# A change to a kernel

A Trainium2 kernel in raw Bass. Each change is traced through the code before it is run; then its result is given, and at the end why.

## The inputs

From the reference program:

~~~python
D_MODEL = 1024
BATCH = 1
SEQ = 256
DEPTH = 2
CHUNK = 64
Q_BLOCK = 128
HEAD_DIM = 64
N_HEADS_TOTAL = D_MODEL // HEAD_DIM
N_HEADS_B = N_HEADS_TOTAL // 4
N_HEADS_A = (N_HEADS_TOTAL - N_HEADS_B) // 2
N_HEADS_C = N_HEADS_TOTAL - N_HEADS_A - N_HEADS_B
DIFF_QK_DIM = HEAD_DIM // 2
DIFF_V_DIM = HEAD_DIM
WIDTH_A = N_HEADS_A * HEAD_DIM
WIDTH_B = N_HEADS_B * DIFF_V_DIM
WIDTH_C = N_HEADS_C * HEAD_DIM
B_QK_WIDTH = N_HEADS_B * 2 * DIFF_QK_DIM
D_MIX = WIDTH_A + WIDTH_B + WIDTH_C
IN_COLS = 3 * WIDTH_A + 2 * B_QK_WIDTH + WIDTH_B + 3 * WIDTH_C
LEFT_CHUNKS = 8
BAND = (LEFT_CHUNKS + 1) * CHUNK
REL_CLIP = 128
D_FF = 2816
NORM_EPS = 1e-6
NEG_INF = -1e30
FFN_RESIDUAL_WEIGHT = 0.5
MEM_LEN = 256
NSA_HEADS = 8
NSA_GROUPS = 2
NSA_HEAD_DIM = 64
CMP_BLOCK = 32
CMP_STRIDE = 16
CMP_HIDDEN = 4 * NSA_HEAD_DIM
SEL_BLOCK = 64
N_SEL = 16
WINDOW = 512
NSA_QBLOCK = 64
FORCE_SCORE = 1e4
GLA_HEADS = 4
GLA_HEAD_DK = 64
GLA_HEAD_DV = 128
GLA_RANK = 16
GLA_TAU = 16.0
def setup_inputs(seed=0):
    out = dict(first_inputs(seed))
    for name, value in second_inputs(seed + 1).items():
        if name != "x":
            out[name + "_2"] = value
    return out
def setup_inputs(seed=0):
    import zlib
    import numpy as np
    out = dict(_drawn_inputs(seed))
    spreads = {}
    factors = {'diff_lambda_q1': 3.687,
     'diff_lambda_k1': 8.0,
     'mem_2': 2.956,
     'ln_mix_2': 8.0,
     'b_merge_2': 8.0,
     'nsa_q_norm_2': 8.0,
     'nsa_k_norm_2': 8.0,
     'cmp_pe_2': 30.772,
     'gla_b_gate_2': 8.0,
     'gla_norm_2': 8.0,
     'mem_norm_2': 8.0,
     'mem_w_kv_2': 2.824,
     'mem_q_norm_2': 8.0,
     'mem_k_norm_2': 8.0,
     'ln_mlp_2': 5.934}
    for name, (base, spread) in spreads.items():
        noise = np.random.default_rng([zlib.crc32(name.encode()), seed]).standard_normal(out[name].shape)
        drawn = base * np.exp(spread * noise) if base else spread * noise
        out[name] = jnp.asarray(drawn.astype(out[name].dtype))
    for name, factor in factors.items():
        out[name] = (out[name] * factor).astype(out[name].dtype)
    return out
~~~

## The kernel

This version passes the check below. Parts that the changes do not touch are left out, as marked.

~~~python
import math
from contextlib import ExitStack
import numpy as np
import concourse.bass as bass
from concourse import mybir
F32 = mybir.dt.float32
F32R = mybir.dt.float32r
I32 = mybir.dt.int32
ALU = mybir.AluOpType
ACT = mybir.ActivationFunctionType
AX = mybir.AxisListType
P = 128
S = 256
MT = S // P
D = 1024
KD = D // P
L = 2
# ... lines 18 to 34 left out
PIECES = L * (PIECES1 + PIECES2)
STREAM = PIECES + RING
assert PIECES1 % RING == 0 and PIECES2 % RING == 0
LEVELS = (128, 64, 32, 16, 8, 4, 2, 1)
class At:
    def __init__(self, sem, value):
        self.sem, self.value = sem, value
class Queue:
    def __init__(self, engine, sem):
        self.engine, self.sem = engine, sem
        self.n, self.seen = 0, {}
    def after(self, *steps):
        for step in steps:
            if isinstance(step, At):
                self.engine.wait_ge(step.sem, step.value)
                continue
            queue, n = step
            if self.seen.get(id(queue), 0) < n:
                self.engine.wait_ge(queue.sem, n)
                self.seen[id(queue)] = n
        return self.engine
    def step(self, instruction):
        instruction.then_inc(self.sem, 1)
        self.n += 1
        return (self, self.n)
    def restart(self):
        self.n, self.seen = 0, {}
def build(nc, T):
    with ExitStack() as stack:
        build_in(nc, T, stack)
def build_in(nc, T, stack):
    def sb(name, shape, dtype=F32):
        return stack.enter_context(nc.sbuf_tensor(name, list(shape), dtype))
    def sem(name):
        return stack.enter_context(nc.semaphore(name))
    pe, dve, act, pool, sp = nc.tensor, nc.vector, nc.scalar, nc.gpsimd, nc.sync
    three = [pe.engine, act.engine, dve.engine]
# ... lines 72 to 80 left out
    memkv = sb("memkv", [P, MT, 1024])
# ... lines 82 to 85 left out
    special = sb("special", [P, 5888])
    extra = sb("extra", [P, 2048])
    small = sb("small", [P, 512])
    psum = stack.enter_context(nc.psum_tensor("psum", [P, 8, 512], F32))
    ident = consts[:, 0:128]
    tri = consts[:, 128:256]
    ones = consts[:, 256:384]
    strict = consts[:, 512:640]
    causal = consts[:, 640:896]
    cmp_table = consts[:, 896:928].rearrange("p (m n) -> p m n", m=MT)
    cmp_valid = consts[:, 928:960].rearrange("p (m n) -> p m n", m=MT)
    own_values = consts[:, 960:968]
    own_keys = consts[0:32, 968:970]
    inv_freq = consts[:, 976:984]
    f32 = lambda a: a.bitcast(F32)
    s_landed = [sem(f"s_landed{i}") for i in range(RING)]
    s_hi = sem("s_hi")
    s_lo = sem("s_lo")
# ... lines 104 to 110 stand in the diff
    s_prod = sem("s_prod")
    s_turn = sem("s_turn")
    s_ahi = sem("s_ahi")
    s_alo = sem("s_alo")
# ... lines 115 to 121 stand in the diff
        for slot in range(RING):
            sp.wait_ge(s_lo, turn * RING + slot + 1)
            sp.dma_start(raw[:, slot, :], T["stream"][(turn + 1) * RING + slot]).then_inc(s_landed[slot], 16)
    with pool.Fori(0, STREAM // RING) as turn:
        for slot in range(RING):
            pool.wait_ge(s_hi, turn * RING + slot + 1)
            pool.tensor_tensor(lo[:, slot, :], raw[:, slot, :], f32(hi[:, slot, :]),
                               ALU.subtract).then_inc(s_lo, 1)
    def round_piece(first, c):
        slot = c % RING
        act.wait_ge(s_landed[slot], first * (16 // RING) + 16 * (c // RING + 1))
        act.activation(hi[:, slot, :], raw[:, slot, :], ACT.Copy).then_inc(s_hi, 1)
    def next_piece(first, c):
        act.wait_ge(s_used, first + c + 1)
# ... lines 136 to 142 left out
    def strip(first, c, a_hi, a_lo, bank, between=None, parts=None):
        for j in range(4):
            slot = next_piece(first, c + j)
            PE.after(*(parts[j:j + 1] if parts else ()))
# ... lines 147 to 180 left out
                after_first(PE.step(last))
                for i in range(1, n_kt):
                    act.wait_ge(s_used, first + c + i + 1)
                    round_piece(first, c + i + AHEAD)
        return At(s_used, first + (c + n_kt + 1))
    def exp_and_ln():
        act.preload_act_table_set("natural_log_exp_and_others")
    def rsqrt(v, t, y, *ready):
        s = AC.step(AC.after(*ready).activation(t, v, ACT.Ln))
        s = AC.step(AC.after(s).activation(y, t, ACT.Exp, scale=-0.5))
        s = VE.step(VE.after(s, *ready).tensor_tensor(t, y, y, ALU.mult))
        s = VE.step(VE.after(s).tensor_tensor(t, t, v, ALU.mult))
        s = VE.step(VE.after(s).tensor_scalar(t, t, -0.5, 1.5, ALU.mult, ALU.add))
        return VE.step(VE.after(s).tensor_tensor(y, y, t, ALU.mult))
# ... lines 195 to 201 stand in the diff
        ss, t, y = cells
        for m in range(MT):
            s = AC.step(AC.after(*ready).activation(scratch[:, m, :], src[:, m, :], ACT.Square,
                                                    accum_out=ss[:, m:m + 1]))
        s = VE.step(VE.after(s).tensor_scalar(ss, ss, 1.0 / D, EPS, ALU.mult, ALU.add))
        return rsqrt(ss, t, y, s)
    def to_features(src, gain, out_hi, out_lo, banks, done):
        parts, turned = [], {}
        for m in range(MT):
            for pair, bank in enumerate(banks):
                pe_ = PE.after(*done[m])
                for i in range(2):
                    k = 2 * pair + i
                    t = pe_.transpose(psum[:, bank, i * S + m * P:i * S + m * P + P], src[:, m, k * P:k * P + P],
                                      ident)
                turned[pair] = PE.step(t) if m else None
        for pair, bank in enumerate(banks):
            kts = [(2 * pair + i, psum[:, bank, i * S:i * S + S]) for i in range(2)]
            for k, part in kts:
                a = AC.step(AC.after(turned[pair]).activation(out_hi[:, k, :], part, ACT.Copy,
                                                              scale=1.0 if gain is None else gain[:, k:k + 1]))
            for k, part in kts:
                b = VE.step(VE.after(a).scalar_tensor_tensor(out_lo[:, k, :], part,
                                                             1.0 if gain is None else gain[:, k:k + 1],
                                                             f32(out_hi[:, k, :]), ALU.mult, ALU.subtract))
            parts.append(b)
        return parts
    def add_norm(gain, bank, m, *ready):
# ... lines 230 to 234 left out
        VE.step(VE.after(s).tensor_scalar(v, ss, 1.0 / D, EPS, ALU.mult, ALU.add))
# ... lines 236 to 238 left out
        return VE.step(VE.after(s).scalar_tensor_tensor(x[:, m, :], work_post[:, m, :], y, x[:, m, :], ALU.mult,
                                                        ALU.add))
    def add_plain(bank, m, *ready):
        f = psum[:, bank + 2 * m:bank + 2 * m + 2, :].rearrange("p a b -> p (a b)")
        return VE.step(VE.after(*ready).tensor_tensor(x[:, m, :], x[:, m, :], f, ALU.add))
    def feed_forward(first, c, strips, gated, strips_before, parts, scale, finish):
# ... lines 245 to 249 left out
        def project(base, c, n, parts=None):
            pe.wait_ge(s_prod, n + 1)
            done = strip(base, c, h_hi, h_lo, 0, parts=parts)
            for q in (act, dve):
                q.wait_ge(done.sem, done.value)
# ... lines 255 to 289 left out
        project(first, c, n0, parts)
# ... lines 291 to 296 left out
        whole = left // per_turn
        if whole:
            with nc.Fori(0, whole, engines=three) as i:
# ... lines 300 to 323 left out
    def pipeline(units):
        states = [None] * len(units)
        def do(part, i):
            if 0 <= i < len(units) and units[i][part]:
                states[i] = units[i][part](i % 2, states[i])
# ... lines 329 to 335 left out
    stat = [[cell(8) for _ in range(6)] for _ in range(2)]
    def softmax_parts(slot, products, ready, tables, segments, row_tiles=False, scales=False):
# ... lines 338 to 345 left out
        for i, ((col, width), table) in enumerate(zip(segments, tables)):
# ... lines 347 to 351 left out
            else:
                a = VE.step(dve.tensor_tensor_reduce(prob[:, w], psum[:, bank, w], table, 1.0, HUGE, ALU.add, ALU.min,
# ... lines 354 to 406 left out
                s = AC.step(AC.after(end, *ready).activation(dst[:, m, :], src, ACT.Copy, scale=y[:, m:m + 1]))
            else:
                s = VE.step(VE.after(end, *ready).tensor_scalar(dst[:, m, :], src, y[:, m:m + 1], None, ALU.mult))
        return s
    def load(target, source, s=None, **how):
        act.dma_start(target, source, **how).then_inc(s or s_par, 16)
        loads[0] += not s
    loads = [0]
    x_cells = (cell(2), cell(2), cell(2))
    scale = x_cells[2]
    f_cells = (cell(2), cell(2), cell(2), cell(2))
    eps = cell(1)
    work_sq = big[:, 2048:4096].rearrange("p (m d) -> p m d", m=MT)
# ... lines 420 to 433 stand in the diff
    def end_layer():
        nc.multi_engine_barrier(three)
        for one in layer_sems:
            act.sem_clear(one)
        start_counts()
        nc.multi_engine_barrier(three)
        for queue in (PE, AC, VE):
            queue.restart()
        for reads in (score_read, prob_read, pt_read):
# ... lines 443 to 458 stand in the diff
    lam_t = special[:, 1280:1312]
    ob = special[:, 1536:2048]
    ob2 = special[:, 2048:2560]
    lb = [special[:, 2560 + 384 * i:2944 + 384 * i] for i in range(2)]
    lams = cell(8)
    c_ratio = [cell(2), cell(2)]
    r0 = cell(8)
# ... lines 466 to 472 stand in the diff
        for i in range(3):
# ... lines 474 to 480 stand in the diff
        for i, weight in enumerate((0.5, 1.0, 0.5)):
            post_ready = VE.step(dve.tensor_scalar(post[i], post[i], weight / -2, None, ALU.mult))
        VE.after(post_ready)
        done = feed_forward(first, 0, FFN_STRIPS, True, 0, parts, scale, lambda m, end: add_norm(post[0], 4, m, end))
        parts = to_features(x, pre1[:, 1, :], h_hi, h_lo, (2, 3, 4, 5), done)
        x_scale = row_scale(x, work_sq, x_cells, *done[1])
        s = VE.step(dve.tensor_scalar(band, band, -1.0, None, ALU.mult))
        band_ready = VE.step(VE.after(s).memset(band[0:64, :, 192:256], BIG))
        for i in range(2):
            s = VE.step(VE.after(s).tensor_tensor_reduce(lam_t, lam_in[:, 2 * i, :], lam_in[:, 2 * i + 1, :], 1.0,
                                                 0.0, ALU.mult, ALU.add, lams[:, i:i + 1]))
        s = AC.step(AC.after(s).activation(lams[:, 2:4], lams[:, 0:2], ACT.Exp))
        s = VE.step(VE.after(s).tensor_tensor(lams[:, 4:5], lams[:, 3:4], lams[:, 2:3], ALU.subtract))
        lam_ready = VE.step(VE.after(s).tensor_tensor(lams[:, 5:6], lams[:, 4:5], lam_c[:, 0:1], ALU.subtract))
        minus_lam = lams[:, 5:6]
        gain_ready = VE.step(dve.tensor_scalar(subln, subln, lam_c[:, 1:2], None, ALU.mult))
        done = {}
        def diff_units():
            units = []
            for h in range(NB):
                for m in range(MT):
                    def score(slot, _, h=h, m=m):
# ... lines 503 to 511 left out
                    def finish(slot, s, h=h, m=m):
# ... lines 513 to 519 left out
                        return VE.step(VE.after(c1).scalar_tensor_tensor(
                            prob[:, 0:keys], prob[:, S:S + keys], c_ratio[slot][:, 0:1], prob[:, 0:keys],
                            ALU.mult, ALU.add))
# ... lines 523 to 537 left out
        def diff():
# ... lines 539 to 550 left out
            s = VE.step(VE.after(s).tensor_reduce(ob_s, q3, AX.X, ALU.add))
            s = VE.step(VE.after(s).tensor_scalar(ob_s, ob_s, 1.0 / 64, EPS, ALU.mult, ALU.add))
# ... lines 553 to 555 left out
            s = VE.step(VE.after(s, gain_ready).tensor_tensor(o3, o3, subln.unsqueeze(1).broadcast_to((P, 8, 64)),
# ... lines 557 to 569 left out
        def head_units(col, kind, ready):
            units = []
            for h in range(6):
# ... lines 573 to 575 left out
                def band_score(slot, _, h=h, q=q, k=k):
# ... lines 577 to 582 left out
                def stick_score(slot, _, q=q, k=k):
# ... lines 584 to 601 left out
                def stick_turn(slot, s):
# ... lines 603 to 609 left out
                    s = VE.step(VE.after(t, *pt_read.get(slot, ())).tensor_tensor(w, lb[slot], psum[:, TURNED, 0:384],
                                                                                  ALU.add))
# ... lines 612 to 649 left out
        for i in range(COLS1 // 512):
            bank = 2 * (i % 2)
            PE.after(*([done[i - 2]] if i > 1 else []))
            end = strip(first, c, h_hi, h_lo, bank, between, None if i else parts)
# ... lines 654 to 665 left out
            while kt not in y_done:
                between()
            PE.after(y_done[kt])
            rows(first, c + i, kt, y_hi, y_lo, 0, i == 0, False)
            between()
        while work:
            between()
        PE.after(*(y_done[kt] for kt in OUT_ORDER[-2:]))
        x_done = []
        end = last_rows(first, c + KD - 2, OUT_ORDER[-2], 2, y_hi, y_lo, 0,
                        lambda end: x_done.append((add_norm(post[1], 0, 0, end),)))
        x_done.append((add_norm(post[1], 0, 1, end),))
        c += KD
        parts = to_features(x, pre1[:, 2, :], h_hi, h_lo, (4, 5, 6, 7), x_done)
# ... lines 680 to 685 stand in the diff
    masks = special[:, 0:1024].rearrange("p (i q) -> p i q", i=8)
    b_merge = special[:, 1024:4096]
    gain12 = special[:, 4096:4864]
    gla_gain = special[:, 4864:4865]
# ... lines 690 to 696 stand in the diff
    znq = big[:, 0:2048].rearrange("p (m c) -> p m c", m=MT)
    z3 = big[:, 2048:2640].rearrange("p (m c) -> p m c", m=MT)
    gqk = big[:, 2640:3664].rearrange("p (m c) -> p m c", m=MT)
    gv = big[:, 3664:4688].rearrange("p (m c) -> p m c", m=MT)
    gr = big[:, 4688:5712].rearrange("p (m c) -> p m c", m=MT)
    mq = big[:, 5712:6736].rearrange("p (m c) -> p m c", m=MT)
    merge = big[:, 6736:12880].rearrange("p (m c) -> p m c", m=MT)
    windows = [[big[:, 6736 + 512 * kv:7248 + 512 * kv]]
               + [w[:, 2 * kv:2 * kv + 2, :].rearrange("p a b -> p (a b)") for w in (y_hi, y_lo)] for kv in range(2)]
    doubled = big[:, 8784:9808]
    decays = merge[:, :, 2 * D:3 * D].rearrange("p m (l t) -> p m l t", l=4)
# ... lines 708 to 714 stand in the diff
    pc = extra[:, 1312:1568]
    pct = extra[:, 1568:1824]
    hid_rows = extra[0:32, 0:512]
# ... lines 718 to 724 stand in the diff
    mn16, sum16, inv16 = cell(16), cell(16), cell(16)
    s24, t24, y24 = cell(24), cell(24), cell(24)
    s8, t8, y8 = cell(8), cell(8), cell(8)
# ... lines 728 to 768 stand in the diff
            s2 = VE.step(VE.after(s).tensor_tensor(tmp, a_, b_, ALU.mult))
        s = VE.step(VE.after(s2).tensor_tensor(x1, tmps[0], tmps[1], ALU.subtract))
        return VE.step(VE.after(s).tensor_tensor(x2, tmps[2], tmps[3], ALU.add))
    def head_norm(flat, groups, width, scratch, cells, gain, *ready):
        v3 = flat.rearrange("p (g d) -> p g d", d=width)
        sq, t_, y_ = (c_[:, 0:groups] for c_ in cells)
        s = AC.step(AC.after(*ready).activation(scratch, flat, ACT.Square))
        s = VE.step(VE.after(s, *ready).tensor_reduce(sq, scratch.rearrange("p (g d) -> p g d", d=width), AX.X, ALU.add))
        s = VE.step(VE.after(s).tensor_scalar(sq, sq, 1.0 / width, EPS, ALU.mult, ALU.add))
        s = rsqrt(sq, t_, y_, s)
        s = VE.step(VE.after(s).tensor_tensor(v3, v3, y_.unsqueeze(2).broadcast_to((P, groups, width)), ALU.mult))
        if gain is None:
# ... lines 781 to 790 stand in the diff
        load(mem_gain, T["mem_gain"][layer])
# ... lines 792 to 807 stand in the diff
            sq8, t_8, y_8 = s8, t8, y8
            for m in range(MT):
                for h in range(4):
                    s = AC.step(AC.after(got["mq"], got["nsa"]).activation(
                        softf[:, P * (4 * m + h):P * (4 * m + h + 1)], mq[:, m, P * h:P * h + P], ACT.Square, accum_out=sq8[:, 4 * m + h:4 * m + h + 1]))
            s = VE.step(VE.after(s).tensor_scalar(sq8, sq8, 1.0 / P, EPS, ALU.mult, ALU.add))
            q_scale = rsqrt(sq8, t_8, y_8, s)
            yield
            for m in range(MT):
                for h in range(4):
                    s = AC.step(AC.after(got["mk"]).activation(
                        softf[:, 1024 + P * (4 * m + h):1024 + P * (4 * m + h + 1)], memkv[:, m, P * h:P * h + P],
                        ACT.Square, accum_out=k8[:, 4 * m + h:4 * m + h + 1]))
            s = VE.step(VE.after(s).tensor_scalar(k8, k8, 1.0 / P, EPS, ALU.mult, ALU.add))
            s = rsqrt(k8, kt8, ky8, s)
            k3 = memkv[:, :, 0:512].rearrange("p m (h d) -> p m h d", h=4)
# ... lines 824 to 829 left out
            s = turn_qk(mq, [(P * h, qT[:, h, :], mem_gain[:, 0:1]) for h in range(4)], (got["mq"], gain_ready))
            yield
            s = turn_qk(memkv, [(P * h, kT[:, h, :], mem_gain[:, 1:2]) for h in range(4)], (k_s,))
# ... lines 833 to 835 left out
            for h in range(4):
                def score(slot, _, h=h, s=s):
# ... lines 838 to 842 left out
                def out(slot, s, h=h):
                    pe_ = PE.after(s, *bank_read[OUT])
                    for k in range(2):
                        t = pe_.matmul(psum[:, OUT, 0:S], memkv[:, k, 512 + P * h:640 + P * h],
# ... lines 847 to 857 left out
        def nsa_prep():
# ... lines 859 to 862 left out
            ready = (s, got["nk"], gain_ready, *idle)
            for m in range(MT):
                a = AC.step(AC.after(*ready).activation(sq[:, m * 768:m * 768 + 768], z4[:, m, :], ACT.Square))
            s = VE.step(VE.after(a, *ready).tensor_reduce(s24, sq.rearrange("p (g d) -> p g d", d=64), AX.X, ALU.add))
            s = VE.step(VE.after(s).tensor_scalar(s24, s24, 1.0 / 64, EPS, ALU.mult, ALU.add))
# ... lines 868 to 873 left out
            for m in range(MT):
                s = VE.step(VE.after(s2).tensor_tensor(z4[:, m, :], z4[:, m, :], gain12, ALU.mult))
            yield
            for m in range(MT):
                q4 = z4[:, m, :].rearrange("p (h d) -> p h d", d=64)
                cos, sin = (trig[:, f, m, :].unsqueeze(1).broadcast_to((P, 12, 8)) for f in range(2))
# ... lines 880 to 896 left out
        def windows_of(kv):
# ... lines 898 to 907 left out
            for g in range(2):
                ps4 = psum[:, bank, g * S:g * S + S].rearrange("p (n j r) -> p r j n", j=8, r=2)
                for par in range(2):
                    for half in range(2):
                        pr = slice(64 * par, 64 * par + 64)
                        src = ps4[pr, par, :, half:half + 15]
                        a = VE.step(VE.after(z_).tensor_tensor(
                            whole[pr, 8 * half:8 * half + 8, g, 0:15], src,
                            pe_rows[pr, kv, 8 * half:8 * half + 8].unsqueeze(2).broadcast_to((64, 8, 15)), ALU.add))
# ... lines 917 to 936 left out
        def hidden():
            h_, a_, b_ = hid
# ... lines 939 to 945 left out
            s = VE.step(VE.after(s).tensor_scalar(a_, a_, 0.044715, 1.0, ALU.mult, ALU.add))
            s = VE.step(VE.after(s).tensor_tensor(a_, a_, h_, ALU.mult))
            s = VE.step(VE.after(s).tensor_scalar(a_, a_, -50.0, None, ALU.max))
            s = AC.step(AC.after(s).activation(a_, a_, ACT.Exp, scale=-2.0 * math.sqrt(2.0 / math.pi)))
            s = VE.step(VE.after(s).tensor_scalar(a_, a_, 1.0, None, ALU.add))
            s = VE.step(VE.after(s).reciprocal(b_, a_))
            got["hid"] = VE.step(VE.after(s).tensor_tensor(h_, h_, b_, ALU.mult))
        def nsa():
            hidden()
            yield
            h4 = hid[0].rearrange("p (k e n) -> p k e n", k=2, e=2)
            pe_ = PE.after(got["hid"], *bank_read[TURNED])
# ... lines 958 to 961 left out
            s = VE.step(VE.after(s).tensor_tensor_reduce(tmp32, kcn, kcn, 1.0, 0.0, ALU.mult, ALU.add, c1_[0:32, :]))
            s = VE.step(VE.after(s).tensor_scalar(c1_[0:32, :], c1_[0:32, :], 1.0 / 64, EPS, ALU.mult, ALU.add))
            s = rsqrt(c1_[0:32, :], c2_[0:32, :], c3_[0:32, :], s)
            s = VE.step(VE.after(s).scalar_tensor_tensor(kcn, kcn, c3_[0:32, 0:1], cmp_gain, ALU.mult, ALU.mult))
            s = rotate(kcn, 1, trig[0:32, 0, 2, :], trig[0:32, 1, 2, :], [tmp32[:, 8 * i:8 * i + 8] for i in range(4)],
# ... lines 967 to 970 left out
            r_ = VE.step(VE.after(got["hid"]).tensor_copy(
# ... lines 972 to 988 left out
            s = VE.step(VE.after(s).tensor_scalar(gates, gates, 1.0, None, ALU.add))
# ... lines 990 to 996 left out
            def cmp_score(slot, _):
# ... lines 998 to 1007 left out
                for m in range(MT):
                    s = VE.step(VE.after(t).tensor_tensor(g3(pc, m), g3(psum[:, bank, :], m), tab(cmp_table, m),
                                                          ALU.add))
# ... lines 1011 to 1018 left out
                s = VE.step(VE.after(s2).tensor_reduce(sum16, all3, AX.X, ALU.add))
# ... lines 1020 to 1037 left out
            for j in range(4):
                for b in range(2):
                    for g in range(2):
                        half = slice(64 * g, 64 * g + 64)
                        def score(slot, _, j=j, b=b, g=g, half=half):
# ... lines 1043 to 1050 left out
                            col = S * (j % 2)
                            if b == 0 and g == 0:
                                PE.after(got["pct"], *bank_read[OUT]).matmul(
                                    psum[:, OUT, col:col + S], vb[:, j * P:j * P + P], pct, start=True, stop=False,
                                    skip_group_check=True)
                            PE.after(s)
                            v = z3[:, :, b * P + 64 * g:b * P + 64 * g + 64]
                            t = PE.step(causal_out(slot, s, 64 * g, v, col, False, True))
                            pt_read[slot] = (t,)
                            if b == 1 and g == 1:
                                s = split_out(psum[:, OUT, col:col + S], y_hi[:, j, :], y_lo[:, j, :], t)
                                bank_read[OUT] = (s,)
                                y_done[0].append(s)
                        units.append((score, finish, lambda slot, s: turn_blocks(slot, s, BLOCKS), None, out))
# ... lines 1065 to 1070 stand in the diff
            for m in range(MT):
                t = pe_.transpose(psum[0:16, TURNED, m * P:m * P + P], z3[:, m, 280:296], ident)
            t = PE.step(t)
            qk = s
            s = VE.step(VE.after(t).tensor_copy(glow, psum[0:16, TURNED, 0:S]))
            bank_read[TURNED] = (s,)
            yield
            pe_ = PE.after(s, *score_read.get(0, ()))
            for i in range(2):
                t = pe_.matmul(psum[:, SCORE[0], i * S:i * S + S], w_gate[:, i * P:i * P + P], glow, start=True,
                               stop=True, skip_group_check=True)
            t = PE.step(t)
            zt, ab, b_sum = qT[:, 2:4, :], kT[:, 2:4, :], softf[:, 0:512].rearrange("p (i t) -> p i t", i=2)
            idle = idle_now()
            for i in range(2):
                s = VE.step(VE.after(t).tensor_scalar(zt[:, i, :], psum[:, SCORE[0], i * S:i * S + S],
                                                      b_gate[:, i:i + 1], None, ALU.add))
# ... lines 1088 to 1092 left out
            for i in range(2):
                s2 = VE.step(VE.after(s, *idle).tensor_tensor_scan(ab[:, i, :], consts[:, 256:512], zt[:, i, :], 0.0,
                                                                   ALU.mult, ALU.add))
# ... lines 1096 to 1098 left out
            q_buf = memkv[:, :, :].rearrange("p m c -> p (m c)").rearrange("p (l t) -> p l t", l=8)
# ... lines 1100 to 1102 left out
            for hp in range(2):
# ... lines 1104 to 1120 left out
                for hh in range(2):
                    for m in range(MT):
                        half_ = slice(64 * hh, 64 * hh + 64)
                        h = 2 * hp + hh
                        def score(slot, _, m=m, half_=half_, h=h, hp=hp, ready=ready):
# ... lines 1126 to 1138 left out
                            s = VE.step(VE.after(t).tensor_tensor(
                                prod.rearrange("p (i q) -> p i q", i=8),
                                psum[:, 4:6, :].rearrange("p a (i q) -> p (a i) q", i=4), masks, ALU.mult))
                            score_read[0] = score_read[1] = (s,)
                            s = VE.step(VE.after(s, *prob_read.get(slot, ())).tensor_reduce(
                                att[slot], prod.rearrange("p (i q) -> p q i", i=8), AX.X, ALU.add))
# ... lines 1145 to 1171 left out
            s = VE.step(VE.after(s).tensor_scalar(s8, s8, 1.0 / P, EPS, ALU.mult, ALU.add))
# ... lines 1173 to 1199 left out
        dests = {"mq": mq, "nq": znq[:, :, 0:512], "nk": znq[:, :, 512:1024], "z3": z3, "gqk": gqk, "gv": gv,
                 "mk": memkv[:, :, 0:512], "mv": memkv[:, :, 512:1024]}
        free = {0: (), 2: ()}
        n_merge = 0
        for i, name in enumerate(names):
# ... lines 1205 to 1218 left out
            else:
                end = strip(first, c, h_hi, h_lo, bank, between, parts if i == 0 else None)
            c += 4
            if name == "merge":
                cols = slice(512 * n_merge, 512 * n_merge + 512)
                for m in range(MT):
                    s = VE.step(VE.after(end, x_scale).scalar_tensor_tensor(
                        merge[:, m, cols], psum[:, bank + m, :], scale[:, m:m + 1], b_merge[:, cols], ALU.mult, ALU.add))
                n_merge += 1
            elif name == "gr":
                for m in range(MT):
                    s = AC.step(AC.after(end, x_scale).activation(gr[:, m, :], psum[:, bank + m, :], ACT.Silu,
                                                                  scale=scale[:, m:m + 1]))
                exp_and_ln()
            elif name in ("mk", "mv"):
                s = take_out(dests[name], bank, end, i % 2, m_cells[2], m_scale, x_scale)
            else:
                s = take_out(dests[name], bank, end, i % 2, scale, x_scale)
# ... lines 1237 to 1246 stand in the diff
                work.append(nsa_prep())
            if name == "mq":
                work.append(mem_attention())
            between()
        for m in range(MT):
            for b in (2, 0, 1):
                w = merge[:, m, b * D:b * D + D]
                gate_done = AC.step(AC.after(s).activation(w, w, ACT.Sigmoid))
        exp_and_ln()
        merge_done = []
        def take_branch(b, m, end):
            f = psum[:, 2 * m:2 * m + 2, :].rearrange("p a b -> p (a b)")
            g_ = merge[:, m, b * D:b * D + D]
            s = VE.step(VE.after(end, gate_done).tensor_tensor(g_, g_, f, ALU.mult))
            if b != 2:
                s = VE.step(VE.after(s).tensor_tensor(merged[:, m, :], merged[:, m, :], g_, ALU.add))
# ... lines 1263 to 1284 left out
        end = last_rows(first, c + 2, 2, 2, y_hi, y_lo, 0, lambda end: take_branch(0, 0, end))
        take_branch(0, 1, end)
        c += 4
        parts = to_features(merged, None, h_hi, h_lo, (4, 5, 6, 7), merge_done)
        for i in range(KD - 2):
            PE.after(parts[i // 2])
            rows(first, c + i, i, h_hi, h_lo, 0, i == 0, False)
        PE.after(parts[-1])
        x_done = []
        end = last_rows(first, c + KD - 2, KD - 2, 2, h_hi, h_lo, 0, lambda end: x_done.append((add_plain(0, 0, end),)))
        x_done.append((add_plain(0, 1, end),))
        c += KD
        parts = to_features(x, pre2[:, 1, :], h_hi, h_lo, (4, 5, 6, 7), x_done)
# ... lines 1298 to 1303 stand in the diff
    act.wait_ge(s_used, PIECES)
    round_piece(0, PIECES + AHEAD)
    act.dma_start(T["out"].rearrange("b (m p) d -> p (b m) d", p=P), x[:, :, :]).then_inc(s_out, 16)
    act.wait_ge(s_out, 16)
    act.wait_ge(s_lo, STREAM)
def pieces_of(w, cols):
    K, N = w.shape
    per = PIECE // cols
    a = w.reshape(K // P // per, per, P, N // cols, cols)
    return a.transpose(3, 0, 2, 1, 4).reshape(-1, P, PIECE)
def ffn_pieces(up, down, strips, rows_per):
    u = up.reshape(strips, 4, P, PIECE)
    d = down.reshape(strips, rows_per, P, PIECE)
# ... lines 1317 to 1319 left out
    return np.concatenate(out + [d[-1]])
def swiglu_pieces(gate, up, down):
    both = np.concatenate([gate.reshape(D, FFN_STRIPS, 256), up.reshape(D, FFN_STRIPS, 256)], 2).reshape(D, -1)
    return ffn_pieces(pieces_of(both, 512), pieces_of(down, 1024), FFN_STRIPS, 2)
def stream_of(a):
    parts = []
    for l in range(L):
# ... lines 1327 to 1329 left out
        w = np.concatenate([qb, kb, vb, qc, kc, vc, qa, ka, va], 1)
        parts += [swiglu_pieces(a["ffn1_w_gate"][l], a["ffn1_w_up"][l], a["ffn1_w_down"][l]),
# ... lines 1332 to 1334 left out
    for l in range(L):
# ... lines 1336 to 1338 left out
        pad = np.zeros((D, 216), np.float32)
        before = np.concatenate([ks, kw, kc, vc, q, mq, gr, vs, vw, g, gl, pad, gq, gk, gv], 1)
        wb = a["w_branch_2"][l]
        nsa_rows = wb[0].reshape(2, 4, 64, D).transpose(1, 0, 2, 3).reshape(512, D)
        parts += [pieces_of(before[:, 0:512], 512), pieces_of(a["mem_w_kv_2"][l], 512), pieces_of(before[:, 512:], 512),
# ... lines 1344 to 1347 left out
    parts.append(np.zeros((STREAM - PIECES, P, PIECE), np.float32))
    out = np.concatenate(parts)
    assert out.shape[0] == STREAM, out.shape
    return out
def shape_constants():
    p, q = np.arange(P)[:, None], np.arange(P)[None, :]
    keys = np.arange(S)[None, :]
    c = np.zeros((P, 1024), np.float32)
# ... lines 1356 to 1363 left out
        c[:, 896 + 16 * m:912 + 16 * m] = np.where(seen, 0, BIG)
        c[:, 928 + 16 * m:944 + 16 * m] = seen
    c[:, 960:968] = p // 16 == np.arange(8)[None, :]
    c[:32, 968:970] = p[:32] // 16 == np.arange(2)[None, :]
    c[:, 976:984] = np.power(np.float32(500000.0), -np.arange(8, dtype=np.float32) / 8)
    dist = np.abs(P + p - keys).astype(np.float32)
    late = np.where((keys // 64) > (P + p) // 64, BIG, 0).astype(np.float32)
    slopes = np.exp2(-8.0 * np.arange(1, NB + 1, dtype=np.float32) / NB)
    alibi = np.concatenate([np.float32(s) * dist + late for s in slopes], 1).astype(np.float32)
    masks = np.zeros((P, 8, P), np.float32)
    for i, half in enumerate(LEVELS[1:]):
        masks[:, i] = (p // (2 * half) == q // (2 * half)) & (p % (2 * half) < half) & (q % (2 * half) >= half)
    masks[:, 7] = p == q
# ... lines 1377 to 1382 stand in the diff
    import concourse.bacc as bacc
    from concourse.bass_utils import run_bass_kernel_spmd
    a = {k: np.asarray(v) for k, v in inputs.items()}
    consts, alibi, masks, lam = shape_constants()
    rel = np.clip(P - np.arange(-127, 256), -128, 128) + 128
    band = a["rel_bias"][:, :, rel]
    at = np.arange(S)[None, :] - np.arange(P)[:, None] + 127
# ... lines 1390 to 1401 stand in the diff
        "b_gate": by_tile(a["gla_b_gate_2"]),
        "b_merge": a["b_merge_2"].reshape(L, -1),
        "gain12": np.concatenate([np.tile(a["nsa_q_norm_2"], (1, 8)), np.tile(a["nsa_k_norm_2"][:, 1], (1, 2)),
                                  np.tile(a["nsa_k_norm_2"][:, 2], (1, 2))], 1),
        "gla_gain": a["gla_norm_2"],
        "mem_gain": np.stack([a["mem_q_norm_2"], a["mem_k_norm_2"]], 2),
        "cmp_gain": a["nsa_k_norm_2"][:, 0],
    }
    nc = bacc.Bacc("TRN2", target_bir_lowering=False, num_devices=1)
    T, feed = {}, {}
    for name, v in arrays.items():
        feed[f"in_{name}"] = np.ascontiguousarray(v)
        T[name] = nc.dram_tensor(f"in_{name}", v.shape, mybir.dt.from_np(v.dtype), kind="ExternalInput").ap()
    T["out"] = nc.dram_tensor("out", (1, S, D), F32, kind="ExternalOutput").ap()
    build(nc, T)
    return run_bass_kernel_spmd(nc, [feed], core_ids=[0]).results[0]["out"]
~~~

## The check

Each version is built for the chip and then run in the instruction-level simulator with its race detector on. The run must end, and the outputs must be finite and agree with the reference within bounds. A version can fail by a data race, a semaphore race, a deadlock, NaN or inf, wrong values, a read of memory that it has not written, or a refusal by the build. The simulator fills memory that was never written with NaN and refuses most reads of bytes that still belong to an earlier tile.

## Change 1, to the kernel above

~~~diff
--- before.py
+++ after.py
@@ -104,7 +104,8 @@
     s_used = sem("s_used")
     PE, AC, VE = (Queue(e, sem(n)) for e, n in ((pe, "s_pe"), (act, "s_act"), (dve, "s_dve")))
     s_pre = sem("s_pre")
-    s_mem = sem("s_mem")
+    s_pre2 = sem("s_pre2")
+    s_masks = sem("s_masks")
     s_par = sem("s_par")
     s_gu = sem("s_gu")
     s_silu = sem("s_silu")
@@ -115,7 +116,7 @@
     s_down = sem("s_down")
     s_out = sem("s_out")
     ffn_sems = [s_gu, s_silu, s_prod, s_turn, s_ahi, s_alo, s_down]
-    layer_sems = [PE.sem, AC.sem, VE.sem, s_pre, s_mem, s_par] + ffn_sems
+    layer_sems = [PE.sem, AC.sem, VE.sem, s_par] + ffn_sems
     for slot in range(RING):
         sp.dma_start(raw[:, slot, :], T["stream"][slot]).then_inc(s_landed[slot], 16)
     with sp.Fori(0, STREAM // RING - 1) as turn:
@@ -195,7 +196,7 @@
     small_at = [0]
     def cell(n):
         small_at[0] += n
-        assert small_at[0] <= 512, small_at
+        assert small_at[0] <= 500, small_at
         return small[:, small_at[0] - n:small_at[0]]
     def row_scale(src, scratch, cells, *ready):
         exp_and_ln()
@@ -420,14 +421,18 @@
     work_act = big[:, 0:1024].rearrange("p (m d) -> p m d", m=MT)
     work_prod = big[:, 1024:2048].rearrange("p (m d) -> p m d", m=MT)
     work_post = big[:, 4096:6144].rearrange("p (m d) -> p m d", m=MT)
+    pre1 = special[:, 1024:1048].rearrange("p (i k) -> p i k", i=3)
+    pre2 = special[:, 5536:5560].rearrange("p (i k) -> p i k", i=3)
+    hid = [extra[:, 512 + 128 * i:640 + 128 * i] for i in range(3)]
+    trig = extra[:, 1872:1920].rearrange("p (f m i) -> p f m i", f=2, m=3)
     s_const = sem("s_const")
+    load(x[:, :, :], T["x"].rearrange("b (m p) d -> p (b m) d", p=P), s_const)
     load(consts[:, :], T["consts"], s_const)
-    load(x[:, :, :], T["x"].rearrange("b (m p) d -> p (b m) d", p=P), s_const)
-    load(special[:, 0:1024], T["special1"], s_const)
+    load(pre1, T["pre1"][0], s_pre)
     for c in range(AHEAD):
         round_piece(0, c)
     for queue in (PE, AC, VE):
-        queue.engine.wait_ge(s_const, 48)
+        queue.engine.wait_ge(s_const, 32)
     def start_counts():
         act.sem_inc(s_prod, 1)
         act.sem_inc(s_turn, 1)
@@ -443,16 +448,49 @@
             reads.clear()
         bank_read[TURNED] = bank_read[OUT] = ()
         loads[0] = 0
+    def load_next(layer):
+        load(pre2, T["pre2"][layer], s_pre2)
+        load(memkv[:, :, :], T["mem"].rearrange("b (m p) d -> p (b m) d", p=P), s_pre2)
+    pos_i = small[:, 500:503].bitcast(I32)
+    pos_f = small[:, 504:507]
+    s_rot = sem("s_rot")
+    s = VE.step(dve.memset(small[:, 500:503], 0.0))
+    AC.after(s)
+    for m in range(MT):
+        load(pos_i[:, m:m + 1], T["positions"].rearrange("b (p o) -> p (b o)", o=1)[m * P:m * P + P, :], s_rot)
+    ends = T["positions"].rearrange("b (n t) -> (b n) t", t=16)
+    for g in range(2):
+        load(pos_i[16 * g:16 * g + 15, 2:3], ends[1:16, 15:16], s_rot, allow_slow_non_contiguous=True)
+    dve.wait_ge(s_rot, 64)
+    s = VE.step(dve.tensor_copy(pos_f, pos_i))
+    ang = hid[0][:, 0:48].rearrange("p (f m i) -> p f m i", f=2, m=3)
+    angf, turns, turns_i = hid[0][:, 0:48], hid[1][:, 0:48], hid[2][:, 0:48].bitcast(I32)
+    for m in range(3):
+        s = VE.step(VE.after(s).tensor_scalar(ang[:, 1, m, :], inv_freq, pos_f[:, m:m + 1], None, ALU.mult))
+    s = VE.step(VE.after(s).tensor_copy(ang[:, 0], ang[:, 1]))
+    s = VE.step(VE.after(s).tensor_scalar(turns, angf, 1.0 / (2 * math.pi), None, ALU.mult))
+    s = VE.step(VE.after(s).tensor_copy(turns_i, turns))
+    s = VE.step(VE.after(s).tensor_copy(turns, turns_i))
+    rest = 2 * math.pi - 6.28125
+    c_mid = float(np.float32(np.round(rest * 2 ** 21) / 2 ** 21))
+    for part in (6.28125, c_mid, rest - c_mid):
+        s = VE.step(VE.after(s).scalar_tensor_tensor(angf, turns, -part, angf, ALU.mult, ALU.add))
+    s = VE.step(VE.after(s).tensor_scalar(angf[:, 0:24], angf[:, 0:24], math.pi / 2, None, ALU.add))
+    for _ in range(2):
+        s = VE.step(VE.after(s).tensor_scalar(turns, angf, math.pi, -2 * math.pi, ALU.is_gt, ALU.mult))
+        s = VE.step(VE.after(s).tensor_tensor(angf, angf, turns, ALU.add))
+        s = VE.step(VE.after(s).tensor_scalar(turns, angf, -math.pi, 2 * math.pi, ALU.is_lt, ALU.mult))
+        s = VE.step(VE.after(s).tensor_tensor(angf, angf, turns, ALU.add))
+    s = VE.step(VE.after(s).tensor_scalar(angf, angf, 3.1415925, -3.1415925, ALU.min, ALU.max))
+    s = AC.step(AC.after(s).activation(extra[:, 1872:1920], angf, ACT.Sin))
     dve.memset(eps, EPS)
-    loads[0] = 0
+    load_next(0)
     act.sem_inc(s_used, 1)
-    start_counts()
-    nc.multi_engine_barrier(three)
+    end_layer()
     z1 = big[:, 0:6144].rearrange("p (m c) -> p m c", m=MT)
     post = [big[:, 6144 + 1024 * i:7168 + 1024 * i] for i in range(3)]
     band = big[:, 9216:10752].rearrange("p (h k) -> p h k", h=NA)
     alibi = special[:, 0:1024].rearrange("p (h k) -> p h k", h=NB)
-    pre1 = special[:, 1024:1048].rearrange("p (i k) -> p i k", i=3)
     lam_in = special[:, 1056:1056 + 128].rearrange("p (i k) -> p i k", i=4)
     lam_c = special[:, 1184:1186]
     subln = special[:, 1216:1280]
@@ -466,7 +504,7 @@
     ob_s, ob_t, ob_y = cell(8), cell(8), cell(8)
     with nc.Fori(0, L, engines=three) as layer:
         first = layer * PIECES1
-        load(pre1, T["pre1"][layer], s_pre)
+        load(special[:, 0:1024], T["special1"])
         load(lam_in, T["lams"][layer].partition_broadcast(P))
         load(lam_c, T["lam_const"][layer].partition_broadcast(P))
         load(subln, T["subln"][layer].partition_broadcast(P))
@@ -474,7 +512,7 @@
             load(post[i], T["post1"][layer, i].partition_broadcast(P))
         load(band, T["band"][layer])
         for queue in (AC, VE):
-            queue.engine.wait_ge(s_pre, 16)
+            queue.engine.wait_ge(s_pre, layer * 16 + 16)
         parts = to_features(x, pre1[:, 0, :], h_hi, h_lo, (2, 3, 4, 5), ((), ()))
         AC.after(row_scale(x, work_sq, x_cells))
         dve.wait_ge(s_par, 16 * loads[0])
@@ -680,6 +718,8 @@
         s = row_scale(x, work_sq, x_cells, *x_done[1])
         AC.after(s)
         VE.after(s)
+        AC.after(parts[-1])
+        load(pre1, T["pre1"][layer + 1], s_pre)
         feed_forward(first, c, FFN_STRIPS, True, FFN_STRIPS, parts, scale, lambda m, end: add_norm(post[2], 4, m, end))
         assert c + FFN_PIECES == PIECES1
         end_layer()
@@ -690,7 +730,6 @@
     w2 = special[:, 4992:5248].rearrange("p (k e d) -> p k e d", k=2, e=2)
     w_gate = special[0:16, 5248:5504]
     pe_rows = special[:, 5504:5536].rearrange("p (k j) -> p k j", k=2)
-    pre2 = special[:, 5536:5560].rearrange("p (i k) -> p i k", i=3)
     b_gate = special[:, 5560:5562]
     mem_gain = special[:, 5568:5570]
     cmp_gain = special[0:32, 5824:5888]
@@ -708,7 +747,6 @@
     merged = merge[:, :, 2 * D:3 * D]
     softf = soft[:, :, :, :].rearrange("p a b c -> p (a b c)")
     vb = extra[:, 0:512]
-    hid = [extra[:, 512 + 128 * i:640 + 128 * i] for i in range(3)]
     hid_rep = extra[:, 896:1152].rearrange("p (e c) -> p e c", e=2)
     kb = extra[0:32, 1152:1280]
     kbd = extra[:, 1280:1312]
@@ -718,7 +756,6 @@
     att = [pc[:, 0:128], pc[:, 128:256]]
     att_off = pct[:, 0:128]
     gates = extra[:, 1824:1872].rearrange("p (m c) -> p m c", m=MT)
-    trig = extra[:, 1872:1920].rearrange("p (f m i) -> p f m i", f=2, m=3)
     glow = extra[0:16, 512:768]
     kcn = extra[0:32, 1920:1984]
     tmp32 = extra[0:32, 1984:2048]
@@ -728,41 +765,6 @@
     m_cells = (cell(2), cell(2), cell(2))
     k8, kt8, ky8 = cell(8), cell(8), cell(8)
     c1_, c2_, c3_ = cell(1), cell(1), cell(1)
-    pos_i = small[:, 500:503].bitcast(I32)
-    pos_f = small[:, 504:507]
-    assert small_at[0] <= 500
-    s_rot = sem("s_rot")
-    s = VE.step(dve.memset(small[:, 500:503], 0.0))
-    AC.after(s)
-    for m in range(MT):
-        load(pos_i[:, m:m + 1], T["positions"].rearrange("b (p o) -> p (b o)", o=1)[m * P:m * P + P, :], s_rot)
-    ends = T["positions"].rearrange("b (n t) -> (b n) t", t=16)
-    for g in range(2):
-        load(pos_i[16 * g:16 * g + 15, 2:3], ends[1:16, 15:16], s_rot, allow_slow_non_contiguous=True)
-    load(special[:, 0:1024], T["masks"], s_rot)
-    dve.wait_ge(s_rot, 80)
-    s = VE.step(dve.tensor_copy(pos_f, pos_i))
-    ang = hid[0][:, 0:48].rearrange("p (f m i) -> p f m i", f=2, m=3)
-    angf, turns, turns_i = hid[0][:, 0:48], hid[1][:, 0:48], hid[2][:, 0:48].bitcast(I32)
-    for m in range(3):
-        s = VE.step(VE.after(s).tensor_scalar(ang[:, 1, m, :], inv_freq, pos_f[:, m:m + 1], None, ALU.mult))
-    s = VE.step(VE.after(s).tensor_copy(ang[:, 0], ang[:, 1]))
-    s = VE.step(VE.after(s).tensor_scalar(turns, angf, 1.0 / (2 * math.pi), None, ALU.mult))
-    s = VE.step(VE.after(s).tensor_copy(turns_i, turns))
-    s = VE.step(VE.after(s).tensor_copy(turns, turns_i))
-    rest = 2 * math.pi - 6.28125
-    c_mid = float(np.float32(np.round(rest * 2 ** 21) / 2 ** 21))
-    for part in (6.28125, c_mid, rest - c_mid):
-        s = VE.step(VE.after(s).scalar_tensor_tensor(angf, turns, -part, angf, ALU.mult, ALU.add))
-    s = VE.step(VE.after(s).tensor_scalar(angf[:, 0:24], angf[:, 0:24], math.pi / 2, None, ALU.add))
-    for _ in range(2):
-        s = VE.step(VE.after(s).tensor_scalar(turns, angf, math.pi, -2 * math.pi, ALU.is_gt, ALU.mult))
-        s = VE.step(VE.after(s).tensor_tensor(angf, angf, turns, ALU.add))
-        s = VE.step(VE.after(s).tensor_scalar(turns, angf, -math.pi, 2 * math.pi, ALU.is_lt, ALU.mult))
-        s = VE.step(VE.after(s).tensor_tensor(angf, angf, turns, ALU.add))
-    s = VE.step(VE.after(s).tensor_scalar(angf, angf, 3.1415925, -3.1415925, ALU.min, ALU.max))
-    s = AC.step(AC.after(s).activation(extra[:, 1872:1920], angf, ACT.Sin))
-    end_layer()
     def rotate(q4, heads_n, cos, sin, tmps, s):
         x1, x2 = q4[..., 0:8], q4[..., 8:16]
         for tmp, a_, b_ in ((tmps[0], x1, cos), (tmps[1], x2, sin), (tmps[2], x2, cos), (tmps[3], x1, sin)):
@@ -781,10 +783,9 @@
             return s
         return VE.step(VE.after(s).tensor_tensor(v3, v3, gain.unsqueeze(1).broadcast_to((P, groups, width)),
                                                  ALU.mult))
+    load(special[:, 0:1024], T["masks"], s_masks)
     with nc.Fori(0, L, engines=three) as layer:
         first = layer * PIECES2 + L * PIECES1
-        load(pre2, T["pre2"][layer], s_pre)
-        load(memkv[:, :, :], T["mem"].rearrange("b (m p) d -> p (b m) d", p=P), s_mem)
         for target, name in ((w2, "w2"), (w_gate, "w_gate"), (pe_rows, "pe"), (b_gate, "b_gate")):
             load(target, T[name][layer])
         load(gla_gain, T["gla_gain"][layer].rearrange("(p o) -> p o", o=1))
@@ -792,16 +793,11 @@
         for target, name in ((b_merge, "b_merge"), (gain12, "gain12")):
             load(target, T[name][layer].partition_broadcast(P))
         load(cmp_gain, T["cmp_gain"][layer].partition_broadcast(32))
-        for queue in (AC, VE):
-            queue.engine.wait_ge(s_pre, 16)
+        for queue in (PE, AC, VE):
+            queue.engine.wait_ge(s_pre2, layer * 32 + 32)
         c = 0
         parts = to_features(x, pre2[:, 0, :], h_hi, h_lo, (4, 5, 6, 7), ((), ()))
         x_scale = row_scale(x, work_sq, x_cells)
-        for queue in (PE, VE):
-            queue.engine.wait_ge(s_par, 16 * loads[0])
-        s = VE.step(dve.tensor_scalar(gain12[:, 0:512], gain12[:, 0:512], -0.125, None, ALU.mult))
-        gain_ready = VE.step(VE.after(s).tensor_scalar(mem_gain[:, 0:1], mem_gain[:, 0:1], -128.0 ** -0.5, None,
-                                                       ALU.mult))
         y_done = {b: [] for b in range(3)}
         got = {}
         def mem_attention():
@@ -1065,6 +1061,7 @@
             yield from pipeline(units)
         tmp_v = hid[1][:, 0:64]
         def gla():
+            dve.wait_ge(s_masks, 16)
             s = turn_qk(gqk, [(P * i, qT[:, i, :], 0.125) for i in range(2)]
                         + [(256 + P * i, kT[:, i, :], 1.0) for i in range(2)], (got["gqk"],))
             pe_ = PE.after(*bank_read[TURNED])
@@ -1237,10 +1234,13 @@
             free[bank] = (s,)
             got[name] = s
             if name == "nk":
-                for queue in (PE, AC, VE):
-                    queue.engine.wait_ge(s_mem, 16)
                 mem_parts = to_features(memkv, pre2[:, 2, :], y_hi, y_lo, (4, 5, 6, 7), ((), ()))
                 m_scale = row_scale(memkv, mem_sq, m_cells)
+                for queue in (PE, VE):
+                    queue.engine.wait_ge(s_par, 16 * loads[0])
+                s = VE.step(dve.tensor_scalar(gain12[:, 0:512], gain12[:, 0:512], -0.125, None, ALU.mult))
+                gain_ready = VE.step(VE.after(s).tensor_scalar(mem_gain[:, 0:1], mem_gain[:, 0:1], -128.0 ** -0.5, None,
+                                                               ALU.mult))
             if name == "mv":
                 work.append(make_windows())
             if name == "nq":
@@ -1298,6 +1298,8 @@
         s = row_scale(x, work_sq, x_cells, *x_done[1])
         AC.after(s)
         VE.after(s)
+        AC.after(parts[-1])
+        load_next(layer + 1)
         feed_forward(first, c, MLP_STRIPS, False, 0, parts, scale, lambda m, end: add_plain(4, m, end))
         assert c + MLP_STRIPS * 8 == PIECES2
         end_layer()
@@ -1377,6 +1379,8 @@
     lam = [0.8 - 0.6 * math.exp(-0.3 * l) for l in range(L)]
     lam = np.array([[v, 1.0 - v] for v in lam], np.float32)
     return c, alibi, masks.reshape(P, 1024), lam
+def for_next(a):
+    return np.concatenate([a, a[-1:]])
 def by_tile(g):
     return np.ascontiguousarray(np.swapaxes(g.reshape(g.shape[:-1] + (-1, P)), -1, -2))
 def kernel(**inputs):
@@ -1390,12 +1394,12 @@
     arrays = {
         "stream": stream_of(a), "x": a["x"], "mem": a["mem_2"], "positions": a["positions_2"].astype(np.int32),
         "consts": consts, "special1": alibi, "masks": masks, "lam_const": lam,
-        "pre1": np.stack([by_tile(a[n]) for n in ("ffn1_pre_g", "mix_pre_g", "ffn2_pre_g")], 2),
+        "pre1": for_next(np.stack([by_tile(a[n]) for n in ("ffn1_pre_g", "mix_pre_g", "ffn2_pre_g")], 2)),
         "post1": np.stack([a[n] for n in ("ffn1_post_g", "mix_post_g", "ffn2_post_g")], 1),
         "lams": np.stack([a["diff_lambda_" + n] for n in ("q1", "k1", "q2", "k2")], 1),
         "subln": a["diff_subln_g"],
         "band": np.ascontiguousarray(band[:, :, at].transpose(0, 2, 1, 3)),
-        "pre2": np.stack([by_tile(a[n]) for n in ("ln_mix_2", "ln_mlp_2", "mem_norm_2")], 2),
+        "pre2": for_next(np.stack([by_tile(a[n]) for n in ("ln_mix_2", "ln_mlp_2", "mem_norm_2")], 2)),
         "w2": np.ascontiguousarray(a["cmp_w2_2"].reshape(L, 2, 2, P, 64).transpose(0, 3, 1, 2, 4)),
         "w_gate": a["gla_w_gate_2"],
         "pe": np.ascontiguousarray(a["cmp_pe_2"].reshape(L, 2, 16, P).transpose(0, 3, 1, 2)),
~~~

### Trace

1. Hunks, in the diff's order.
- Semaphores: `s_mem` goes; `s_pre2` and `s_masks` come.
- `layer_sems` loses `s_pre` and `s_mem`, so neither `s_pre` nor `s_pre2` is cleared per layer.
- `cell` limit 512 becomes 500 columns of `small`.
- `pre1` (special 1024:1048), `pre2` (special 5536:5560), `hid` and `trig` (extra) are defined earlier. The `special1` load leaves setup, `load(pre1, T["pre1"][0], s_pre)` enters, and the `s_const` wait falls from 48 to 32.
- `load_next` is added. The position and angle code moves from between the loops to setup, with the `s_rot` wait falling from 80 to 64. Setup ends in `end_layer()`.
- First loop: `special1` is loaded on `s_par`; the wait becomes `layer * 16 + 16`; `pre1` row `layer + 1` is loaded before the last feed-forward.
- Between the loops: the angle code and an `end_layer()` leave; masks load on `s_masks`.
- Second loop: the `pre2` and `memkv` loads leave the head; the wait becomes `layer * 32 + 32` on three engines; the `s_par` wait and gain scaling move to `nk`; `gla` waits for `s_masks`; `load_next(layer + 1)` comes before the feed-forward.
- Host: `pre1` and `pre2` gain a third row through `for_next`.

2. Setup counts. `x` and `consts` give 2 * 16 = 32 on `s_const`, matching `wait_ge(s_const, 32)`. The position loads number two for `m` and two for `g`, so 64 matches `dve.wait_ge(s_rot, 64)`. The memset of small 500:503 precedes them through `AC.after(s)`. `inv_freq` lies in `consts`, which DVE has waited for. The `pos_i` and `pos_f` columns begin at 500, and the new assert stops every cell at 500. These close.

3. Does the first `end_layer()` lose counts? It runs barrier, `sem_clear`, `start_counts()`, barrier, then restarts the queues. The clears cover PE, AC, VE, `s_par` and the FFN semaphores. No `s_par` load was issued in setup: all its loads pass `s_const`, `s_pre`, `s_rot` or `s_pre2`. `start_counts` follows the clear, so the initial `s_prod` and `s_turn` remain. The old code also followed the Sin with this call, and the work before it is the same kind. The dicts that `end_layer` clears are bound in lines left out; no verdict is taken from them.

4. `pre1` in the first loop. Setup brings `s_pre` to 16.
- Layer 0 waits for 0 * 16 + 16 = 16; near its end ACT loads row 1, to reach 32.
- Layer 1 waits for 32, then loads row 2, which exists because `for_next` makes three rows. That completion brings `s_pre` to 48.

Could the prefetch overwrite a gain still in use? The last reader is `to_features(x, pre1[:, 2, :], ...)`, whose DVE part waits on the ACT step `a`; `AC.after(s)` then waits for a DVE step later than `parts[-1]`. ACT's and DVE's strict FIFO covers the earlier rows. The write after read closes. No wait for 48 has appeared so far.

5. `alibi` on `s_par`. The loop issues eight loads: special1, lam_in, lam_c, subln, three `post`, band. `loads[0]` was zeroed by `end_layer`, so `dve.wait_ge(s_par, 16 * loads[0])` waits for 128. The table is a DVE operand in `tensor_tensor_reduce`. In layer 1 the reload follows the barrier, behind every layer 0 reader. This closes.

6. Do `pre2`, `memkv` and `trig` survive the first loop? The printed special views there are 0:1024, 1024:1048, 1056:1186, 1216:1312, 1536:2560 and `lb`, ending at 2560 + 768 = 3328. `pre2` at 5536 is clear. No printed first-loop line writes `memkv` or `extra`; some lines are left out, so nothing is claimed beyond that.

7. `pre2` and `memkv` counts. `load_next(0)` gives 32, the layer 0 wait. `load_next(1)` gives 64, the layer 1 wait. `load_next(2)` reads the third `pre2` row and brings 96, with no later user. PE, AC and VE all wait, so the transpose of `memkv` at `nk` is covered. The prefetch follows `parts[-1]`, which depends on PE's transposes of `x`; these come after PE's last use of `memkv`, and matmuls complete in program order. The DVE and ACT uses come earlier in their FIFO queues. This closes.

8. Moved waits in the second loop. `gain_ready` is now made after `name == "nk"`. In `stream_of` the first group is `ks, kw, kc, vc`, before q, so `nsa_prep` (appended at `nq`) and `mem_attention` (at `mq`) run later. `b_merge` is read by DVE at `merge`, after DVE's `s_par` wait. The masks are read in `gla` after `dve.wait_ge(s_masks, 16)`; their load follows the barrier that ends the `alibi` reads. These close.

9. Back to the unfinished count in step 4. After layer 1 of the first loop, does any instruction wait for the row 2 DMA into special 1024:1048? The next user of those bytes is `b_merge = special[:, 1024:4096]`, loaded in the second loop by `load(target, T[name][layer].partition_broadcast(P))` from the ACT queue. The second loop formerly waited on `s_pre`; it now waits on `s_pre2`. `end_layer` has only engine barriers and `sem_clear` of semaphores that no longer include `s_pre`. The `s_pre2` value of 32 comes from setup DMAs, and `s_par` counts only `s_par` loads. So the printed code has no wait for `s_pre` at 48.

10. Could queue order stand in? Both transfers are issued by ACT. The Trainium skill's page on DMA says that two DMAs through one engine and queue are not ordered in their writes, and that only the completion semaphore orders them. The feed-forward between them gives time, not an ordering edge. The first `pre1` transfer writes columns 1024 to 1047, and the `b_merge` transfer writes the same columns. These are two unordered writes to the same SBUF. In the old code the `pre1` load of each layer was awaited at 16 inside that same layer, so this is new.

11. `load_next(2)` has no such conflict: in the last layer nothing later touches `pre2` or `memkv`. The layer 0 prefetch of `pre1` is awaited at 32 in layer 1. The surplus prefetch of layer 1 is the only unawaited one whose bytes are reused.

12. Forecast. Counts, rows and write-after-read edges close. The leading fault is the surplus `pre1` DMA, whose destination is reused by `b_merge` with no wait at 48. Finite values would probably still be right, since the time between is long, but a race detector that follows ordering edges should report it at the second loop's `b_merge` load. The residual doubt is whether the detector takes DMAs of one queue as ordered.

Verdict before the run: it fails with a data race (chance of passing: 20 in 100).

### Result

The version failed with a data race.

~~~text
RaceCondition: Single-core race (core 0)
WRITE(special) without proper synchronization with prior op WRITE(special) that updates s_pre to 48, but this WRITE only waited on s_pre >= 32. Both are SDMA packets (numbered per (queue, engine) ring, over the whole run, in the order their producers registered them): prior is packets on HWDGE queue of Activation (qActDynamicHW) engines 0,1,2,3,4,5,6,7,8,9,10,11,12,13,14,15 (#26 on engine 0); current is packets on HWDGE queue of Activation (qActDynamicHW) engines 0,1,2,3,4,5,6,7,8,9,10,11,12,13,14,15 (#34 on engine 0): same ring (engine 0), but no packet from #26 up to (not including) #34 carr [cut]
Prior Instruction I-2721 : ACT DMACopy out=[dt.float32@special_set+1024:[[5888, 128], [1, 24]], R64[Activation_bcreg0_lo:Activation_bcreg0_hi]] in=[dt.float32@in_pre1_set:R[Activation_tmp_2719][[24, 128], [1, 24]], R64[Activation_bcreg0_lo:Activation_bcreg0_hi]] queue=qActDynamicHW mode=Copy oob_is_err=True cce_op=AluOpType.bypass single_packet=False ant_dge_precooked=True  update:S[s_pre]+=16
Current Instruction I-3642 : ACT DMACopy out=[dt.float32@special_set+1024:[[5888, 128], [1, 3072]], R64[Activation_bcreg0_lo:Activation_bcreg0_hi]] in=[dt.float32@in_b_merge_set:R[Activation_tmp_3640][[0, 128], [1, 3072]], R64[Activation_bcreg0_lo:Activation_bcreg0_hi]] queue=qActDynamicHW mode=Copy oob_is_err=True cce_op=AluOpType.bypass single_packet=False ant_dge_precooked=True  update:S[s_par]+=16
~~~

## Trying a fix

Steps 9 and 10 found this fault: I-2721 is the surplus `pre1` load that raises `s_pre` to 48, I-3642 the `b_merge` load over `special` column 1024, ordered only by 32. ACT needs a wait for 48 before it; `load_next(2)` also ends unawaited, at 96.

~~~diff
--- before.py
+++ after.py
@@ -785,4 +785,5 @@
                                                  ALU.mult))
     load(special[:, 0:1024], T["masks"], s_masks)
+    act.wait_ge(s_pre, L * 16 + 16)
     with nc.Fori(0, L, engines=three) as layer:
         first = layer * PIECES2 + L * PIECES1
@@ -1309,4 +1310,5 @@
     act.wait_ge(s_out, 16)
     act.wait_ge(s_lo, STREAM)
+    act.wait_ge(s_pre2, L * 32 + 32)
 def pieces_of(w, cols):
     K, N = w.shape
~~~

`L * 16 + 16` is 48, exactly setup plus two prefetches, and no layer clears `s_pre`, so the wait ends and orders every later ACT load into `special`. DVE reads `b_merge` after `s_par`. The final wait for 96 matches three calls of two loads each. No space is added. The doubt left is a fault in the second loop that the stop at I-3642 hid, perhaps in left-out uses of `extra` or `memkv`. Chance of passing: 87 in 100.

The patched version passed the check.

The run confirms that a wait for 48 ends the race and that the final wait for 96 can be met; the patched version was not run on a chip. The first wait cures the fault and keeps both prefetches, at the cost of holding ACT before the second loop until the spare `pre1` row lands. The final wait adds order that no printed reuse of bytes needs, and was not tested alone.

## Why change 1 failed

The deciding rule is the Trainium skill's on DMA: one queue does not order two writes, and only the full completion increment does. The message likewise does not take the shared ring alone as order.

Before the change each layer of the first loop waited for its own `pre1` load, and `s_pre` was cleared with the layer, so no such load was in flight when `b_merge` was loaded.

A chip has no such guarantee from the queue either. A late `pre1` write would replace 24 columns of `b_merge`, though a whole feed-forward lies between; whether damage would occur was not run.

The trace in hindsight. Step 9 decided it: it followed `s_pre` to 48, found no wait for that value, and found `b_merge` over the same bytes; step 10 supplied the ordering rule. Both hold.

Step 6 rested in part on left-out lines, and said so. The failing run stopped before settling it; the patched version passed without touching those uses.

Step 12's doubt whether the detector takes one queue as order is settled: the message names the same ring and still objects. The patched version supports the closings of steps 2 to 8, since it adds two waits and changes nothing else. It also waits for the loads of `load_next(2)`, at the kernel's end. That values would probably stay right without the wait was not run.

To carry over. When a load is moved to prefetch the next trip, count its increments past the last trip: the surplus load must be left out or be waited for before its bytes are reused, because the write of a later DMA on the same queue is not ordered behind its write.
